# A change to a kernel

A Trainium2 kernel in raw Bass. Each change is traced through the code before it is run; then its result is given, and at the end why.

## The inputs

From the reference program:

~~~python
D_MODEL = 1024
BATCH = 1
SEQ = 512
DEPTH = 2
DEC_BATCH = 1
DEC_SEQ = 256
PAST_LEN = 128
GRID_W = 64
N_BRANCH = 3
BRANCH_WIDTH = D_MODEL // 2
ROPE_THETA = 10000.0
EPS = 1e-6
NEG = -1e30
A_QK_DIM = 64
A_V_DIM = 2 * A_QK_DIM
A_HEADS = BRANCH_WIDTH // A_V_DIM
A_QK_WIDTH = 2 * A_HEADS * A_QK_DIM
Q_BLOCK = 128
B_HEAD_DIM = 64
B_HEADS = BRANCH_WIDTH // B_HEAD_DIM
NA_KH = 8
NA_KW = 16
C_GROUPS = ((128, 1), (512, 4), (2048, 16))
C_HEAD_DIM = 128
C_HEADS_PER_GROUP = BRANCH_WIDTH // C_HEAD_DIM
C_HEADS = len(C_GROUPS) * C_HEADS_PER_GROUP
C_QKV_WIDTH = C_HEADS * C_HEAD_DIM
C_QBLOCK = 64
COL_A_Q = 0
COL_A_K = COL_A_Q + A_QK_WIDTH
COL_A_V = COL_A_K + A_QK_WIDTH
COL_B_Q = COL_A_V + BRANCH_WIDTH
COL_B_K = COL_B_Q + BRANCH_WIDTH
COL_B_V = COL_B_K + BRANCH_WIDTH
COL_C_Q = COL_B_V + BRANCH_WIDTH
COL_C_K = COL_C_Q + C_QKV_WIDTH
COL_C_V = COL_C_K + C_QKV_WIDTH
COL_Z = COL_C_V + C_QKV_WIDTH
COL_G = COL_Z + N_BRANCH * BRANCH_WIDTH
def setup_inputs(seed: int = 0) -> dict:
    key = jax.random.key(seed)
    ks = jax.random.split(key, 22)
    f32 = jnp.float32
    def nrm(k, shape, s):
        return jax.random.normal(k, shape, f32) * s
    def gain(k, shape):
        return 1.0 + 0.02 * jax.random.normal(k, shape, f32)
    return {
        'x_prompt': nrm(ks[0], (BATCH, SEQ, D_MODEL), 1.0),
        'x_sample': nrm(ks[1], (DEC_BATCH, DEC_SEQ, D_MODEL), 1.0),
        'c_prompt': nrm(ks[2], (BATCH, D_MODEL), 1.0),
        'c_sample': nrm(ks[3], (DEC_BATCH, D_MODEL), 1.0),
        'ln_g': gain(ks[4], (DEPTH, D_MODEL)),
        'w_ada': nrm(ks[5], (DEPTH, D_MODEL, 3 * D_MODEL), D_MODEL ** -0.5),
        'b_ada': nrm(ks[6], (DEPTH, 3 * D_MODEL), 0.02),
        'w_in': nrm(ks[7], (DEPTH, D_MODEL, IN_WIDTH), D_MODEL ** -0.5),
        'qn_a': gain(ks[8], (DEPTH, A_QK_DIM)),
        'kn_a': gain(ks[9], (DEPTH, A_QK_DIM)),
        'lam_q1': nrm(ks[10], (DEPTH, A_QK_DIM), 0.1),
        'lam_k1': nrm(ks[11], (DEPTH, A_QK_DIM), 0.1),
        'lam_q2': nrm(ks[12], (DEPTH, A_QK_DIM), 0.1),
        'lam_k2': nrm(ks[13], (DEPTH, A_QK_DIM), 0.1),
        'subln_a': gain(ks[14], (DEPTH, A_V_DIM)),
        'qn_b': gain(ks[15], (DEPTH, B_HEAD_DIM)),
        'kn_b': gain(ks[16], (DEPTH, B_HEAD_DIM)),
        'rpb_b': nrm(ks[17], (DEPTH, B_HEADS, 2 * NA_KH - 1, 2 * NA_KW - 1), 0.1),
        'qn_c': gain(ks[18], (DEPTH, C_HEAD_DIM)),
        'kn_c': gain(ks[19], (DEPTH, C_HEAD_DIM)),
        'w_br': nrm(ks[20], (DEPTH, N_BRANCH, BRANCH_WIDTH, D_MODEL), BRANCH_WIDTH ** -0.5),
        'w_out': nrm(ks[21], (DEPTH, D_MODEL, D_MODEL), D_MODEL ** -0.5),
    }
def setup_inputs(seed=0):
    import zlib
    import numpy as np
    out = dict(_drawn_inputs(seed))
    spreads = {}
    factors = {'ln_g': 6.128,
     'qn_a': 8.0,
     'kn_a': 8.0,
     'lam_q1': 8.0,
     'lam_k1': 8.0,
     'lam_q2': 16.746,
     'lam_k2': 4.44,
     'subln_a': 8.0,
     'qn_b': 8.0,
     'kn_b': 8.0,
     'rpb_b': 8.0,
     'qn_c': 8.0,
     'kn_c': 8.0}
    for name, (base, spread) in spreads.items():
        noise = np.random.default_rng([zlib.crc32(name.encode()), seed]).standard_normal(out[name].shape)
        drawn = base * np.exp(spread * noise) if base else spread * noise
        out[name] = __import__('jax').numpy.asarray(drawn.astype(out[name].dtype))
    for name, factor in factors.items():
        out[name] = (out[name] * factor).astype(out[name].dtype)
    return out
~~~

## The kernel

This version passes the check below. Parts that the changes do not touch are left out, as marked.

~~~python
from contextlib import ExitStack
import math
import numpy as np
import concourse.bass as bass
from concourse import mybir
F32 = mybir.dt.float32
F32R = mybir.dt.float32r
BF16 = mybir.dt.bfloat16
U16 = mybir.dt.uint16
ALU = mybir.AluOpType
ACT = mybir.ActivationFunctionType
AX = mybir.AxisListType
P = 128
D = 1024
DEPTH = 2
SEQ, DEC = 512, 256
TOK = SEQ + DEC
# ... lines 18 to 20 left out
TILES = TOK // P
# ... lines 22 to 28 left out
HEADS = 4
# ... lines 30 to 49 left out
MERGE_ORDER = ("C", "A", "B")
PARKED = ("A", "B")
GROUP_ORDER = (("C", 0), ("zA", 0), ("C", 1), ("zA", 1), ("C", 2), ("zB", 0), ("C", 3),
               ("A", 0), ("A", 1), ("zB", 1), ("A", 2), ("A", 3),
               ("B", 0), ("B", 1), ("B", 2), ("B", 3))
PRODUCTS = (("R", "T1", "S1"), ("P", "W11", "X11"), ("Q", "T2", "S2"), ("R", "W22", "S4"), ("Q", "T3", "S3"),
            ("P", "W21", "X12"), ("Q", "T4", "X22"))
PLACE = {w: i for i, (_, w, _) in enumerate(PRODUCTS)}
# ... lines 58 to 88 left out
def layer_units(l):
    out = []
    def head(kind, h, g=0):
        for t in range(TILES):
            out.append(("q", l, kind, h, g, t))
    for kind in "AB":
        for h in range(HEADS):
            head(kind, h)
    for h in range(HEADS):
# ... lines 98 to 106 left out
LAYER_UNITS = [layer_units(l) for l in range(DEPTH)]
UNITS = [u for units in LAYER_UNITS for u in units]
AT = {u: n for n, u in enumerate(UNITS)}
STRIPS = [(0, s) for s in range(24)] + [(1, s) for s in range(FIRST, 24)]
DOTS = [(*s, g) for s in STRIPS for g in range(2)]
LAST_DOT = {l: (l, 23, 1) for l in range(DEPTH)}
# ... lines 113 to 123 left out
ALL_GROUPS = [g for l in range(DEPTH) for g in groups_of(l)]
# ... lines 125 to 139 left out
def last_group(g):
    return group_after(g) is None
# ... lines 142 to 147 left out
MOVES = {("B", 3, 0, 4): range(0, 4), ("B", 3, 0, 5): range(4, 7), ("C", 0, 0, 0): range(7, KC + 1)}
# ... lines 149 to 152 left out
def opened(u):
    if u[0] == "q":
# ... lines 155 to 157 left out
        if g == 0 and kind in "BC" and h == 0:
            return (l, "A" if kind == "B" else "B", 3, t)
# ... lines 160 to 166 left out
OPENED = [opened(u) for u in UNITS]
ATT = [a for a in OPENED if a is not None]
AT_TILE = {a: n for n, a in enumerate(OPENED)}
ATT_AT = {a: n for n, a in enumerate(ATT)}
assert len(ATT) == len(set(ATT)) == DEPTH * 3 * HEADS * TILES
def narrow(a):
    return a[1] == "C" and a[3] < GROUPS[0][1]
def by_rows(a):
    return a[1] == "A" or narrow(a)
def b_groups(l):
    return [AT[u] for u in ([("q", l, "B", h, 0, t) for h in range(1, HEADS) for t in (1, 3, 5)]
                            + [("q", l, "C", 0, 0, t) for t in (1, 3, 5)] + [("q", l, "C", 0, 1, t) for t in (1, 3)])]
def paired(a):
    return a[1] == "B"
# ... lines 181 to 184 left out
def steps():
    out = [{} for _ in range(6)]
    for n, a in enumerate(OPENED):
        if a is None:
            continue
        at = [n, n + 1, n + 2] * 2
        if paired(a):
            groups, p = b_groups(a[0]), 3 * a[2] + a[3] // 2
            at = groups[p:p + 3] + [g + a[3] % 2 for g in groups[p:p + 3]]
        for d, i in zip(out, at):
# ... lines 195 to 209 stand in the diff
TURNED = turned_events()
TURNED_BEFORE = {e: next((b for b in reversed(TURNED[:n]) if b[0] == e[0]), None)
                 for n, e in enumerate(TURNED)}
def pieces_of(u):
    if u[0] == "q":
        return [("q", *u[1:5], half) for half in range(2)]
# ... lines 216 to 219 left out
for _n, _u in enumerate(UNITS):
    for _p in pieces_of(_u):
        FIRST_USE.setdefault(_p, _n)
        LAST_USE[_p] = _n
# ... lines 224 to 242 left out
FIRST_PIECES = [[p for p in PIECES if p[:3] == ("q", l, "A") and p[3] < 2] for l in range(DEPTH)]
BY_NORM = [p for pieces in FIRST_PIECES for p in pieces]
def split_slots():
    out, before = {}, 0
# ... lines 247 to 250 left out
        before = max(before + 1, free + 1, AT[LAYER_UNITS[p[1]][0]] + 8, min(free + 3, FIRST_USE[p] - 3))
# ... lines 252 to 259 left out
def dot_hosts(l, n):
    busy = range(AT["q", l, "B", 3, 0, 4], AT["q", l, "C", 0, 0, 2] + 1)
    free = [i for i in range(AT["q", l, "A", 1, 0, 2], AT["q", l, "C", 0, 0, 0] + MIX_FROM) if i not in LOW_IN and i not in busy]
    return free[len(free) - n:]
DOT_AT = {d: n for l in range(DEPTH) for d, n in zip([d for d in DOTS if d[0] == l], dot_hosts(l, sum(d[0] == l for d in DOTS)))}
assert len(DOT_AT) == len(DOTS)
DOTS_IN = {}
for _d, _n in DOT_AT.items():
    DOTS_IN.setdefault(_n, []).append(_d)
def strips_after():
    out, s = {}, 0
    for p in PIECES:
        if p[0] != "q" or p[5] != 1 or BEFORE_IN_SLOT[p] is None:
            continue
        now = LAST_USE[BEFORE_IN_SLOT[p]] + 1
        while s < len(STRIPS) and STRIPS[s][0] == p[1] and AT["q", p[1], "A", 1 + p[1], 0, 0] <= now:
# ... lines 276 to 278 left out
            out.setdefault(p, []).append(s)
# ... lines 280 to 285 left out
def mix_units():
    first, out = [], {}
    for at in range(MIX_FROM, 72):
        first += [at] * (2 if at in MIX_TWICE else 1)
    for at, piece in zip(first, MIX_PIECES):
        out.setdefault(at, []).append(piece)
    assert len(first) == len(MIX_PIECES)
# ... lines 293 to 303 left out
    def at(self, event):
        return self.sem, self.value[event]
    def inc(self, event):
        assert self.order[self.told] == event, (self.order[self.told], event)
        self.told += 1
        return self.sem, self.unit
def build(nc, x_in, c_in, w, w_gate, w_branch, w_strip, w_first, rows, cols, ada_first, rpb, ident_in, sum_in, rope_a, rope_c, mask_c, mask_s, mask_b, lam_c, y):
    ctx = ExitStack()
    with ctx:
        place = [16512]
        t_at = {}
        def sb(name, shape, dt=F32, offset=None):
            size = int(np.prod(shape[1:])) * (2 if dt == U16 else 4)
            at = place[0] if offset is None else offset
            t = nc.alloc_sbuf_tensor_at(name, shape, dt, offset=at)
            if offset is None:
                place[0] += -(-size // 32) * 32
            t_at[name] = at
            return t
# ... lines 323 to 326 left out
        for b in range(RING):
            w_hi.append(sb(f"w_hi{b}", [P, PIECE], F32R))
            w_lo.append(sb(f"w_lo{b}", [P, PIECE], F32R))
            w_raw.append(sb(f"w_raw{b}", [P, PIECE], F32, t_at[f"w_lo{b}"]))
# ... lines 331 to 337 left out
        for b, name in enumerate(("yz_hi", "yz_lo"), RING):
            w_hi.append(sb(f"w_hi{b}", [P, PIECE], F32R, t_at[name]))
            w_lo.append(sb(f"w_lo{b}", [P, PIECE], F32R, t_at[name] + 4 * PIECE))
            w_raw.append(sb(f"w_raw{b}", [P, PIECE], F32, t_at[name] + 4 * PIECE))
# ... lines 342 to 361 left out
        probs_t = sb("probs_t", [P, 768])
        square = sb("square", [P, 256])
        gained = sb("gained", [P, 256])
        turned = sb("turned", [P, 256])
# ... lines 366 to 372 stand in the diff
        sq_new = [sb(f"sq_new{b}", [P, 512], F32, mix_at[5] + 4 * 512 * b) for b in range(3)]
        sq_sum = [sb("sq_sum_p", [P, SEQ], F32, t_at["crossed"]), sb("sq_sum_s", [P, DEC], F32, t_at["probs1"] + 4 * 128)]
        assert mix_at[4] + 4 * HK * HALF + 4 * HALF <= t_at["probs0"] and mix_at[5] + 4 * HK * HALF <= t_at["crossed"]
        mix_hi, mix_lo = ([sb(f"mix_{part}{i}", [P, HK, HALF], F32R, mix_at[2 * i + n]) for i in range(3)]
# ... lines 377 to 399 left out
        yz_kept = nc.dram_tensor("yz_kept", (DEPTH * len(PARKED), P, HK, TOK), F32, kind="Internal").ap()
        parked = nc.dram_tensor("parked", (DEPTH * len(PARKED), P, HK, TOK), F32, kind="Internal").ap()
        silu_rows = nc.dram_tensor("silu_rows", (P, KC, 2), F32, kind="Internal").ap()
        ident = sb("ident", [P, P])
# ... lines 404 to 406 left out
        cos_a = sb("rope_a_sb", [P, 2, TILES, 32])
        cos_c = sb("rope_c_sb", [P, 2, TILES, 64])
# ... lines 409 to 412 left out
        lamc = sb("lam_c_sb", [P, DEPTH + 1, 2])
# ... lines 414 to 432 left out
        rden = sb("rden", [P, 4, 2])
# ... lines 434 to 436 left out
        y_ss = sb("y_ss", [P, 3])
        assert place[0] <= nc.sbuf_usable_end, (place[0], nc.sbuf_usable_end)
# ... lines 439 to 442 left out
        ps_pt = pt("ps_pt", 2)
        ps_pv = pt("ps_pv", 1)
# ... lines 445 to 449 left out
        def heads_first(u):
            return u in LAYER_UNITS[u[1]][:TILES]
# ... lines 452 to 455 left out
        layers = range(DEPTH)
        items = [u for u in UNITS if u[0] == "q"]
        roped = [u for u in items if u[2] != "B"]
        zs = [u for u in UNITS if u[0] == "z"]
        kept_zs = [u for u in zs if u[3] < DRAIN - 1]
        bias_parts = [(l, h, part) for l in range(DEPTH) for h in range(HEADS) for part in range(4)]
        halves = [(l, n) for l in range(DEPTH) for n in range(2 * KC)]
# ... lines 463 to 478 left out
        rel_p_in = tally("rel_p_in", [(l, h) for l in layers for h in range(HEADS)], unit=16 * 2)
        rel_s_in = tally("rel_s_in", [(l, h) for l in layers for h in range(HEADS)], unit=16 * 4)
# ... lines 481 to 523 left out
        turned_t = tally("turned_t", TURNED)
        turned_out = tally("turned_out", TURNED)
        score_ready = tally("score_ready", ATT)
        masked = tally("masked", [a for a in ATT if a[1] != "A"])
        top_ready = tally("top_ready", [a for a in ATT if a[1] != "B"])
        ntop_ready = tally("ntop_ready", ATT)
        exp_ready = tally("exp_ready", ATT)
        rden_ready = tally("rden_ready", ATT)
        mix_ready = tally("mix_ready", [a for a in ATT if a[1] == "A"])
        weight_ready = tally("weight_ready", [a for a in ATT if not narrow(a)])
        bias_ready = tally("bias_ready", bias_parts)
        pt_ready = tally("pt_ready", ATT)
        pt_act = tally("pt_act", ATT)
        v_moved = tally("v_moved", [(l, h, t) for l in layers for h in range(HEADS) for t in range(4)], unit=16 * 5)
        pv_ready = tally("pv_ready", ATT)
        y_sq = tally("y_sq", [a for a in ATT if a[1] == "A"])
        y_ln = tally("y_ln", [a for a in ATT if a[1] == "A"])
        y_rstd = tally("y_rstd", [a for a in ATT if a[1] == "A"])
        y_ready = tally("y_ready", [a for a in ATT if by_rows(a)])
        y_out = tally("y_out", [a for a in ATT if not by_rows(a)])
# ... lines 544 to 569 left out
        def gated_in(u):
            if u is None or u[0] != "z" or u[3] < DRAIN - 1:
# ... lines 572 to 590 left out
        def sum_bank(u):
            return dict(P=ps_score[:, 0:HALF], R=ps_score[:, 512:512 + HALF], Q=ps_pt[:, 0:HALF])[PRODUCTS[u[4]][0]]
# ... lines 593 to 620 left out
        def made(u, c0, c1):
            bank = bank_of(u)
            return dict(proj=ps_proj, score=ps_score, turned=ps_pt)[bank_key(u)[0]][:, bank + c0:bank + c1]
        def tile_of(kind, h, g, part, t):
            if kind == "C" and g == 2:
                return own_v[:, t % 5, :] if part == 2 else own_qk[:, t % 2, part, :]
            if kind == "B" and h >= 2 and part == 2 and t == 0:
                return own_v[:, h - 1, :]
            b = 2 if kind == "C" and g == 1 else h % 2
            return qkv[b][:, part, t * P:(t + 1) * P]
# ... lines 631 to 637 stand in the diff
            return ps_pt[:, 512:1024] if second(a) else ps_pt[:, 0:512]
        def probs_block(a, n):
            if second(a):
                return probs[0][:, 512 * (n // 2) + 256 + n % 2 * P:512 * (n // 2) + 256 + (n % 2 + 1) * P]
# ... lines 642 to 646 left out
        def blocks(kind, t):
# ... lines 648 to 650 left out
            if kind == "B":
# ... lines 652 to 656 left out
        def near(n):
            first = AT[LAYER_UNITS[UNITS[n][1]][0]]
            back = [n - i if n - i >= first else None for i in range(4)]
            return (*(None if i is None else OPENED[i] for i in back),
                    *(None if i is None else UNITS[i] for i in back[1:]))
        block = ctx.enter_context(nc.Block())
        @block.sync
        def _(sp):
# ... lines 665 to 680 left out
            def move_values(l, h, t):
                sp.wait_ge(*act_read.at(("q", l, "C", h, 0, t)))
                if h == 0:
                    sp.wait_ge(*pv_ready.at((l, "B", 2, 3)))
# ... lines 685 to 698 left out
            def load_quarters(g):
# ... lines 700 to 702 left out
                for q in QUARTERS:
# ... lines 704 to 707 left out
                    if q == "W12":
# ... lines 709 to 711 left out
                        else:
                            sp.wait_ge(*proj_ready.at(("q", g[0], "C", HEADS - 1, 2, TILES - 1)))
# ... lines 714 to 729 left out
            def load_part(g, n):
                if n == 0:
# ... lines 732 to 734 left out
                    sp.wait_ge(*pv_ready.at((g[0], "C", HEADS - 1, TILES - 1)))
# ... lines 736 to 770 left out
            for p in PIECES:
# ... lines 772 to 781 left out
                if p == PIECES[2]:
                    for k in range(3, KC - 2):
                        load_first(k)
                    for dst, src in ((ident, ident_in), (cos_a, rope_a)):
# ... lines 786 to 795 left out
                if p[0] == "q" and p[5] == 0:
                    if p[2] == "B" and p[3] > 1:
# ... lines 798 to 814 left out
        def _(pool):
# ... lines 816 to 818 left out
            def biases(l, h):
                for part, last in enumerate((2, 3, 4, 5)):
                    if h == 0:
                        pool.wait_ge(*proj_ready.at(("q", l, "A", HEADS - 1, 0, part)))
# ... lines 823 to 826 left out
                    if h > 0:
                        pool.wait_ge(*masked.at((l, "B", h - 1, last)))
# ... lines 829 to 850 left out
        def _(pe):
# ... lines 852 to 858 left out
            def claim(u):
                before = BEFORE_IN_BANK[u]
                if bank_key(u)[0] == "score" and u[1] > 0:
                    pe.wait_ge(*ntop_ready.at((u[1] - 1, "C", HEADS - 1, TILES - 1)))
                elif before is None:
# ... lines 864 to 868 left out
            def multiply(u):
# ... lines 870 to 887 left out
                if x[0] == "S" and before is None:
# ... lines 889 to 902 left out
            def first_columns(k):
# ... lines 904 to 906 left out
                columns_of(ps_pv, k % 2 * 256, 256, first_ada[k]).then_inc(*first_done.inc(k))
# ... lines 908 to 962 left out
            def mean_squares(l, half):
                c0, n = COLS[half]
                pe.wait_ge(*sq_added.at((l, last_square(l, half))))
                pe.matmul(ps_pt[:, half * 512:half * 512 + n], ones[:], sq_sum[half][:], start=True, stop=True
                          ).then_inc(*ms_ready.inc((l, half)))
            def scores(a):
# ... lines 969 to 972 left out
                pe.wait_ge(*turned_out.at(("t", last)))
                if (kind, h, t) == ("A", 0, 0):
                    pe.wait_ge(*dve_read.at(("q", l, "A", 0, 0, JOINT - 1)))
                if ATT_AT[a] and not second(a):
                    before = ATT[ATT_AT[a] - 1]
                    pe.wait_ge(*(exp_ready if before[1] == "A" else ntop_ready).at(before))
                if narrow(a):
# ... lines 980 to 994 left out
                else:
                    for m in range(2):
                        rows_ = slice(64 * m, 64 * m + 64)
                        q, k = qkv[h % 2][rows_, 0, t * P:(t + 1) * P], qkv[h % 2][rows_, 1, g0 * P:g0 * P + keys]
                        if kind == "B" and t < 4:
# ... lines 1000 to 1005 left out
            def turn_probs(a):
                kind, t = a[1], a[3]
                pe.wait_ge(*(exp_ready if narrow(a) else weight_ready).at(a))
                if a[1:] == ("A", 0, 0):
# ... lines 1010 to 1017 stand in the diff
            def values(a):
                l, kind, h, t = a
                pe.wait_ge(*pt_act.at(a))
                if ATT_AT[a] and not second(a):
                    before = ATT[ATT_AT[a] - 1]
                    pe.wait_ge(*(y_ready if by_rows(before) else y_out).at(before))
                blk = blocks(kind, t)
                if narrow(a):
                    pe.wait_ge(*v_moved.at((l, h, 3)))
                    for n in range(4):
                        _, g, vt, vc = blk[n]
                        for i in range(4):
                            op = pe.matmul(ps_pv[32 * i:32 * i + 32, 0:P],
# ... lines 1031 to 1035 left out
                if kind == "B":
                    for n in range(2):
                        for m in range(2):
# ... lines 1039 to 1041 left out
                            op = pe.matmul(ps_pv[vc, c0:c0 + P], tile_of(kind, h, g, 2, vt)[:, vc], probs_block(a, j),
                                           start=n == 0, stop=n == 1)
                else:
                    for n, (_, g, vt, vc) in enumerate(blk):
                        pt, v = probs_t[:, n * P:(n + 1) * P], tile_of(kind, h, g, 2, vt)
                        sta, mov = (pt, v) if kind == "A" else (v, pt)
                        op = pe.matmul(ps_pv[:, 0:P], sta, mov, start=n == 0, stop=n == len(blk) - 1)
                op.then_inc(*pv_ready.inc(a))
            def turn_y(a):
# ... lines 1051 to 1057 stand in the diff
                pe.wait_ge(*qk_ready.at(u))
                pe.transpose(ps_tr[:, 0:P], qk[:, 0:P], ident[:])
                op = pe.transpose(ps_tr[:, P:2 * P], qk[:, P:2 * P], ident[:])
                op.then_inc(*turned_t.inc(("t", u)))
            pe.wait_ge(ones_set, 3)
# ... lines 1063 to 1066 left out
            for n, u in enumerate(UNITS):
                l = u[1]
                a0, a1, a2, a3, u1, u2, u3 = near(n)
# ... lines 1070 to 1073 left out
                    continue
                def between(k):
                    for after, t in late_turns.get(at, ()):
                        if k == after:
                            turn_unit(("q", l, "A", 0, 0, t))
# ... lines 1079 to 1090 stand in the diff
                            turn_unit(u2)
                    if u == ("q", l, "C", 0, 0, 0) and k < KC - 1:
                        pe.wait_ge(*hi_moved.at((l, k + 2)))
                        pe.wait_ge(*lo_moved.at((l, k + 2)))
                    if u == ("q", l, "A", 0, 0, JOINT) and k < KC - 1:
                        pe.wait_ge(*lo_ready.at((l, 1, k + 1)))
                    if u[0] == "q" and u[5] == 0 and k == 3:
                        pe.wait_ge(*w_lo_ready.at(pieces_of(u)[1]))
                if u[0] == "s":
# ... lines 1100 to 1154 left out
                if l + 1 < DEPTH and u == output_unit(l, PROMPT_OUT + 1):
                    mean_squares(l + 1, 0)
        @block.scalar
        def _(act):
# ... lines 1159 to 1180 left out
            def copy_first(k):
# ... lines 1182 to 1184 left out
                act.activation(first_row[:, k % 2, :], ps_pv[:, k % 2 * 256:k % 2 * 256 + 256],
                               ACT.Copy).then_inc(*first_copied.inc(k))
            def roots(l, half):
                c0, n = COLS[half]
                act.wait_ge(*ms_ready.at((l, half)))
                act.activation(rstd_all[:, c0:c0 + n], ps_pt[:, c0:c0 + n], ACT.Ln,
# ... lines 1191 to 1229 left out
            def move_high(l, n):
                act.wait_ge(*proj_ready.at(("q", l, "B", 3, 0, 3)))
# ... lines 1232 to 1235 left out
            def turn_out(u):
                act.wait_ge(*turned_t.at(("t", u)))
# ... lines 1238 to 1242 left out
                if kind == "C" and g == 0 and t < 4:
# ... lines 1244 to 1247 left out
                    act.activation(bass.AP(v.tensor, v.offset + 112, [v.ap[0], [TOK - 112, 2], [1, 16]]),
                                   src[:, :, 112:P], ACT.Copy).then_inc(*turned_out.inc(("t", u)))
                    return
                if kind == "B" and t < 4:
                    first, step = (((t - 1) * P + 64, P - 64) if t in (1, 2) else (3 * P, -3 * P) if t == 0
# ... lines 1253 to 1256 left out
                    act.activation(dst[:, 1, :], ps_tr[:, P:2 * P], ACT.Copy).then_inc(*turned_out.inc(("t", u)))
                    return
                act.activation(dst, ps_tr[:, 0:256].rearrange("p (a b) -> p a b", a=2),
                               ACT.Copy).then_inc(*turned_out.inc(("t", u)))
            def turn_out_y(a):
                l, kind, h, t = a
                act.wait_ge(*turned_t.at(("y", a)))
                if kind == "C":
                    may_store(l, "B")
                dst, src = y_t[:, h, t * P:(t + 1) * P], turned_y(a)
                if kind == "A" and t < 4:
                    v = y_t[:, h, :]
                    dst = bass.AP(v.tensor, v.offset + 4 * t, [v.ap[0], [1, 4], [P, 4], [16, 8]])
                    src = src.rearrange("p (x r k) -> p x r k", x=4, r=4)
                act.activation(dst, src, ACT.Copy,
                               scale=sub_gain[:] if kind == "A" else 1.0).then_inc(*turned_out.inc(("y", a)))
            def may_store(l, kind):
                act.wait_ge(*park_done.at((l, kind)))
            def park(l, kind):
                last = (l, kind, HEADS - 1, TILES - 1)
                if kind == "A":
                    act.wait_ge(*turned_out.at(("y", last)))
# ... lines 1279 to 1281 left out
            def take_y(a):
# ... lines 1283 to 1293 left out
                else:
                    act.activation(y_t[:, h, t * P:(t + 1) * P], ps_pv[:, c1:c1 + P], ACT.Copy).then_inc(*y_out.inc(a))
            def take(u):
                bank, l = bank_of(u), u[1]
                act.wait_ge(*proj_ready.at(u))
                if u[0] == "q":
# ... lines 1300 to 1311 left out
                    if kind == "B" and h >= 2 and t > 0 or (kind, h, g) == ("C", 0, 0) and t >= 4:
                        act.wait_ge(*pv_ready.at((l, "B", h - 2 if kind == "B" else 2, 3 if t < 4 else 5)))
                    dst = v_new[:, t, :] if kind == "C" and g == 0 and t < 4 else tile_of(kind, h, g, 2, t)
                    act.activation(dst, made(u, 256, 384), ACT.Copy).then_inc(*act_read.inc(u))
                else:
                    i = u[3]
                    m = COLS[i % 2][1]
                    if i in (2, 3):
                        act.wait_ge(*pt_ready.at((l, "C", HEADS - 1, TILES - 4 + i)))
# ... lines 1321 to 1337 left out
            def copy_probs(a):
                n = min(512, len(blocks(a[1], a[3])) * P)
                act.wait_ge(*pt_ready.at(a))
                if ATT_AT[a]:
                    act.wait_ge(*pv_ready.at(ATT[ATT_AT[a] - (2 if second(a) else 1)]))
# ... lines 1343 to 1345 left out
                else:
                    act.activation(probs_t[:, 0:n], ps_pt[:, 0:n], ACT.Copy).then_inc(*pt_act.inc(a))
            def exps(a):
                kind, t = a[1], a[3]
                n = ATT_AT[a]
# ... lines 1351 to 1364 left out
            def y_rstds(a):
                n = ATT_AT[a]
                act.wait_ge(*pv_ready.at(a))
                act.wait_ge(*rden_ready.at(a))
                act.activation(square[:, 0:P], ps_pv[:, 0:P], ACT.Square, scale=rden[:, n % 4, 0:1],
                               accum_out=y_ss[:, 0:1]).then_inc(*y_sq.inc(a))
                act.wait_ge(*y_sq.at(a))
                act.activation(y_ss[:, 1:2], y_ss[:, 0:1], ACT.Ln, bias=eps[:],
                               scale=1.0 / P).then_inc(*y_ln.inc(a))
                act.wait_ge(*y_ln.at(a))
                act.activation(y_ss[:, 2:3], y_ss[:, 1:2], ACT.Exp, scale=-0.5).then_inc(*y_rstd.inc(a))
# ... lines 1376 to 1440 left out
            def s_high(g, c):
                i = PLACE[c]
                act.wait_ge(*(combo_ready.at((g, c)) if c in COMBOS else quarter_in[c].at(g)))
                if c == "T4" and group_before(g) is None:
# ... lines 1445 to 1450 left out
            def mix_high(l, m):
# ... lines 1452 to 1454 left out
                else:
                    act.wait_ge(*pv_ready.at((l, "C", HEADS - 1, TILES - 1)))
# ... lines 1457 to 1461 left out
            def begin_output(l):
                out_high(l, OUT_ORDER[-1])
                if l + 1 < DEPTH:
# ... lines 1465 to 1468 left out
                if l + 1 < DEPTH:
                    lambda_exp(l + 1)
            def finish_output(u):
# ... lines 1472 to 1475 left out
                if l + 1 < DEPTH:
# ... lines 1477 to 1488 left out
            for n, u in enumerate(UNITS):
                l = u[1]
                a0, a1, a2, a3, u1, u2, u3 = near(n)
# ... lines 1492 to 1496 left out
                if u == ("q", l, "C", 0, 0, 0):
                    for i in MOVES[u[2:]]:
                        move_high(l, i)
                if u1 is not None and (u1[0] == "q" or u1[0] == "z" and u1[3] < DRAIN - 1):
# ... lines 1501 to 1508 stand in the diff
                    if a[1] == "A":
                        y_rstds(a)
                    elif not by_rows(a):
                        take_y(a)
                for a in COPIED.get(n, ()):
                    copy_probs(a)
                if u2 is not None and u2[0] == "q":
                    turn_out(u2)
                if u[0] == "z" and u[3] == DRAIN:
                    act.preload_act_table_set("silu_and_others")
                    for i in range(DRAIN - 1):
                        curve_kept(("z", l, "C", i))
                if u1 is not None and u1[0] == "z" and u1[3] >= DRAIN - 1:
                    take(u1)
                for kind in PARKED:
                    if n == PARK_IN[l, kind]:
# ... lines 1525 to 1534 left out
                if u1 is not None and u1[0] == "s":
# ... lines 1536 to 1539 left out
                if u[0] in "sb":
                    g, at = group_unit(u), u[4] + (0 if u[0] == "s" else len(PRODUCTS))
                    if group_before(g) is None:
# ... lines 1543 to 1562 left out
                if u == ("z", l, "C", 2) and l + 1 < DEPTH:
# ... lines 1564 to 1566 left out
                if u1 is not None and u1[0] == "b" and u[0] == "o":
# ... lines 1568 to 1570 left out
                if u[0] == "q" and u[2] == "B":
                    for i in MOVES.get(u[2:], ()):
                        move_high(l, i)
                if u1 is not None and u1[0] == "o":
                    finish_output(u1)
                if u[0] == "o" and l + 1 < DEPTH:
# ... lines 1577 to 1579 left out
            for p in range(2 * KC - 3, 2 * KC):
                act.wait_ge(*y_kept[p % 3].at((DEPTH - 1, p)))
        @block.vector
        def _(dve):
# ... lines 1584 to 1591 left out
            dve.tensor_tensor(c_wide[:, :, 0:2], c_silu[:], c_t[:], ALU.mult).then_inc(c_ready, 1)
            mod_steps = [0] * DEPTH
# ... lines 1594 to 1596 left out
            def prepare_rows(l):
# ... lines 1598 to 1602 left out
                after(dve.tensor_tensor(lam_prod[:], lv[:, :, 0, :], lv[:, :, 1, :], ALU.mult))
                dve.wait_ge(*row_in.at(l))
                for kind, d in (("A", 64), ("B", 64), ("C", 128)):
                    r0 = ROW_GAIN[kind]
                    q, k = row[:, r0:r0 + P], row[:, r0 + P:r0 + 2 * P]
                    after(dve.tensor_scalar(q, q, float(d) ** -0.5, -0.5 / d, ALU.mult, ALU.mult))
                    after(dve.tensor_scalar(k, k, -0.5 / d, None, ALU.mult))
                dve.wait_ge(*mod_step.at((l, 0)))
                dve.tensor_reduce(lam[:, 0:2], lam_prod[:], AX.X, ALU.add).then_inc(*lam_sums.inc(l))
            def prepare_lambda(l):
# ... lines 1613 to 1621 left out
                after(dve.tensor_tensor(sub_gain[:], col[:, COL_SUB:COL_SUB + 1], lamrow[:, 1:2], ALU.mult))
                dve.wait_ge(*mod_step.at((l, mod_steps[l] - 1)))
                dve.tensor_tensor(lam[:, 3:4], lam[:, 2:3], lamrow[:, 0:1], ALU.subtract).then_inc(*lam_ready.inc(l))
            def scale_gain(l):
# ... lines 1626 to 1628 left out
                dve.scalar_tensor_tensor(out=gain[:], in0=mod[:, 8:16, :], scalar=1.0, in1=lng, op0=ALU.add,
                                         op1=ALU.mult).then_inc(*mod_ready.inc((l, 0)))
            def first_gain(k):
# ... lines 1632 to 1641 left out
                dve.scalar_tensor_tensor(out=gain[:, k, :], in0=mod[:, 8 + k, :], scalar=1.0, in1=lng, op0=ALU.add,
                                         op1=ALU.mult).then_inc(*mod_ready.inc((0, k)))
                dve.wait_ge(*mod_ready.at((0, k)))
            def add_squares(l, n):
# ... lines 1646 to 1648 left out
                same = [i for i in range(2, n) if squared(l, i)[1] == half]
                if same:
                    dve.wait_ge(*sq_added.at((l, same[-1])))
                dve.tensor_tensor(sq_sum[half][:], sq_sum[half][:], sq_new[n % 3][:, 0:m], ALU.add
                                  ).then_inc(*sq_added.inc((l, n)))
            def normed_chunk(l, half, k):
# ... lines 1655 to 1657 left out
                dve.scalar_tensor_tensor(out=normed[:, slot_of("A", half, k), c0:c0 + n],
                                         in0=merged[:, k, c0:c0 + n],
                                         scalar=gain[:, k, half:half + 1], in1=rstd_all[:, c0:c0 + n],
                                         op0=ALU.mult, op1=ALU.mult).then_inc(*xn_ready.inc((l, half, k)))
# ... lines 1662 to 1711 left out
            def item_begin(u):
# ... lines 1713 to 1723 left out
                dve.tensor_tensor(gained[:], made(u, 0, 256), gains, ALU.mult).then_inc(*dve_read.inc(u))
                if kind in ROPE:
# ... lines 1726 to 1731 left out
                    dve.tensor_tensor(turned[:].rearrange("p (s h d) -> p s h d", h=2, d=hd),
                                      gained[:].rearrange("p (s h d) -> p s h d", h=2, d=hd), cos, ALU.mult
                                      ).then_inc(*cos_done.inc(u))
                    dve.tensor_tensor(crossed[:].rearrange("p (s h d) -> p s h d", h=2, d=hd), swapped, sin, ALU.mult
                                      ).then_inc(*sin_done.inc(u))
            def item_end(u):
# ... lines 1738 to 1742 left out
                dve.scalar_tensor_tensor(out=y1, in0=squares_of(u), scalar=d * EPS, in1=y0, op0=ALU.add,
                                         op1=ALU.mult).then_inc(*newton_step.inc((u, 0)))
# ... lines 1745 to 1751 left out
                dve.tensor_tensor(y2, y1, y0, ALU.mult).then_inc(*newton_step.inc((u, 1)))
# ... lines 1753 to 1756 left out
                dve.scalar_tensor_tensor(out=y3, in0=y2, scalar=-3.0 * d, in1=y0, op0=ALU.add,
                                         op1=ALU.mult).then_inc(*newton_step.inc((u, 2)))
                src = turned if kind in ROPE else gained
                r = bass.AP(y3.tensor, y3.offset, [y3.ap[0], [1, segs], [0, d]])
                if u != items[0]:
                    dve.wait_ge(*turned_t.at(("t", items[items.index(u) - 1])))
# ... lines 1763 to 1765 left out
                dve.tensor_tensor(qk[:].rearrange("p (s d) -> p s d", s=segs),
                                  src[:].rearrange("p (s d) -> p s d", s=segs), r, ALU.mult
                                  ).then_inc(*qk_ready.inc(u))
            def tops(a):
                l, kind, h, t = a
                n = ATT_AT[a]
# ... lines 1772 to 1776 left out
                if paired(a) and ATT_AT[a]:
                    dve.wait_ge(*pt_ready.at(ATT[ATT_AT[a] - 2]))
# ... lines 1779 to 1781 left out
                elif kind == "B":
# ... lines 1783 to 1804 left out
                if kind != "B":
# ... lines 1806 to 1808 left out
                dve.tensor_scalar(dst, src, -1.0, None, ALU.mult).then_inc(*ntop_ready.inc(a))
            def divisors(a):
                l, kind, h, t = a
                i = ATT_AT[a]
# ... lines 1813 to 1815 left out
                dve.reciprocal(rden[:, i % 4, 0:n], den[:, i % 4, 0:n]).then_inc(*rden_ready.inc(a))
                dve.wait_ge(*rden_ready.at(a))
                if narrow(a):
                    return
                if kind != "A":
                    for m in range(n):
                        part = probs[i % 2][:, 512 * m:512 * m + keys] if kind == "B" else probs[i % 2][:, 0:keys + 256]
                        op = dve.tensor_scalar(part, part, rden[:, i % 4, m:m + 1], None, ALU.mult)
                    op.then_inc(*weight_ready.inc(a))
                else:
                    dve.scalar_tensor_tensor(out=mix[:, i % 4, :], in0=rden[:, i % 4, 1:2], scalar=lam[:, 3:4],
                                             in1=den[:, i % 4, 0:1], op0=ALU.mult, op1=ALU.mult
                                             ).then_inc(*mix_ready.inc(a))
                    dve.wait_ge(*mix_ready.at(a))
                    pr = probs[i % 2]
                    dve.scalar_tensor_tensor(out=pr[:, 0:keys], in0=pr[:, 512:512 + keys],
                                             scalar=mix[:, i % 4, 0:1], in1=pr[:, 0:keys], op0=ALU.mult,
# ... lines 1833 to 1849 stand in the diff
                if (s, r) == (0 if l == 0 else FIRST, 0):
                    dve.wait_ge(*rows_in.at(l))
                if r == 0:
                    dve.wait_ge(*strip_in[n % 3].at(n))
                if r == 1:
# ... lines 1855 to 1858 left out
                dve.tensor_tensor_reduce(dot_prod[:], strips[n % 3][:], c_rows[:, :, r], 1.0,
                                         col[:, COL_ADA + 2 * s + r:COL_ADA + 2 * s + r + 1], ALU.mult, ALU.add,
                                         mod[:, s, r:r + 1]).then_inc(*dot_done.inc((l, s, r)))
            def gate(u):
# ... lines 1863 to 1866 left out
                if by_rows(last):
                    dve.wait_ge(*turned_out.at(("y", last)))
                else:
                    dve.wait_ge(*y_out.at(last))
                dve.tensor_tensor(swish_of(u), swish_of(u), y_t[:, i // 2, c0:c0 + m], ALU.mult
# ... lines 1872 to 1878 left out
            def move_low(l, n):
                dve.wait_ge(*proj_ready.at(("q", l, "B", 3, 0, 3)))
# ... lines 1881 to 1884 left out
            def merge(u):
# ... lines 1886 to 1894 left out
                if kind == MERGE_ORDER[0]:
                    if u[3:] == (0, 0):
                        dve.wait_ge(*mix_lo_ready.at((l, MIX_LO_ORDER[-1])))
                    dve.scalar_tensor_tensor(out=out, in0=sig_of[BLOCKS[u[4]]][:], scalar=1.0,
                                             in1=ps_proj[:, bank:bank + HALF], op0=ALU.add, op1=ALU.mult
# ... lines 1900 to 1902 left out
                dve.scalar_tensor_tensor(out=new, in0=sig_of[BLOCKS[u[4]]][:], scalar=1.0,
                                         in1=ps_proj[:, bank:bank + HALF], op0=ALU.add, op1=ALU.mult
# ... lines 1905 to 1937 left out
            def swish_y(g, block_):
                dve.wait_ge(*y_part_in.at((g, block_)))
                dve.wait_ge(*gated.at((g, block_)))
                dve.tensor_tensor(z_sig[block_][:], z_sig[block_][:], y_part[:], ALU.mult).then_inc(*yz_part.inc((g, block_)))
            def combine(g, c):
# ... lines 1943 to 1947 left out
                if c == "T1":
                    dve.wait_ge(*quarter_in["W12"].at(g))
                    dve.wait_ge(*quarter_in["W11"].at(g))
                    first, second_ = w12, s_raw[PLACE["W11"]]
                if c == "T2":
                    dve.wait_ge(*quarter_in["W22"].at(g))
                    dve.wait_ge(*combo_ready.at((g, "T1")))
                    first, second_ = s_raw[PLACE["W22"]], s_raw[PLACE["T1"]]
                if c == "T3":
                    first, second_ = s_raw[PLACE["W22"]], w12
                if c == "T4":
                    dve.wait_ge(*quarter_in["W21"].at(g))
                    dve.wait_ge(*combo_ready.at((g, "T2")))
                    first, second_ = s_raw[PLACE["W21"]], s_raw[PLACE["T2"]]
                dve.tensor_tensor(s_raw[PLACE[c]][:], first[:], second_[:], ALU.subtract
# ... lines 1963 to 2007 left out
            def begin_output(l):
# ... lines 2009 to 2011 left out
                dve.tensor_scalar(mod[:, 16:24, :], mod[:, 16:24, :], 0.5, None, ALU.mult).then_inc(*gate_halved.inc(l))
# ... lines 2013 to 2021 left out
            def finish_output(u):
# ... lines 2023 to 2030 left out
                dve.scalar_tensor_tensor(out=merged[:, f, c0:c0 + m], in0=ps_proj[:, bank:bank + m],
                                         scalar=mod[:, 16 + f, half:half + 1], in1=x_old[p % 3][:, 0:m],
                                         op0=ALU.mult, op1=ALU.add).then_inc(*dve_read.inc(u))
# ... lines 2034 to 2051 left out
            for n, u in enumerate(UNITS):
                l = u[1]
                a0, a1, a2, a3, u1, u2, u3 = near(n)
# ... lines 2055 to 2156 left out
def _masks():
# ... lines 2158 to 2163 left out
    place = (32 * (a[:, None] // 32 + np.arange(2)) - 16)[:, :, None, None] + np.arange(32)
# ... lines 2165 to 2183 left out
def _ada_groups(w_ada):
    strips = np.stack([_strip(w_ada[1 if l == 1 or s < FIRST else 0], s * P).transpose(2, 0, 1).reshape(P, D)
                       for l, s in STRIPS])
    first = np.stack([np.concatenate([_strip(w_ada[0], f * P) for f in (k, KC + k)], axis=2) for k in range(KC)])
# ... lines 2188 to 2202 left out
    for p, at in STORED.items():
# ... lines 2204 to 2265 left out
~~~

## The check

Each version is built for the chip and then run in the instruction-level simulator with its race detector on. The run must end, and the outputs must be finite and agree with the reference within bounds. A version can fail by a data race, a semaphore race, a deadlock, NaN or inf, wrong values, a read of memory that it has not written, or a refusal by the build. The simulator fills memory that was never written with NaN and refuses most reads of bytes that still belong to an earlier tile.

## Change 1, to the kernel above

~~~diff
--- before.py
+++ after.py
@@ -195,15 +195,19 @@
             d.setdefault(i, []).append(a)
     return out
 SCORED, CROSSED, VALUED, TOPPED, COPIED, TAKEN = steps()
-PARK_IN = {(l, "A"): AT_TILE[l, "A", HEADS - 1, TILES - 1] + 3 for l in range(DEPTH)}
+PARK_IN = {(l, "A"): AT_TILE[l, "A", HEADS - 1, TILES - 1] + 4 for l in range(DEPTH)}
 PARK_IN.update({a[:2]: n for n, taken in TAKEN.items() for a in taken if a[1:] == ("B", HEADS - 1, TILES - 1)})
 SWISHED_IN, KEPT_IN = ({AT[("s", *g, 0)] + d: [(g, m)] for g in SWISHED for d, m in zip(at, BLOCKS)}
                        for at in (SWISH_Y_AT, KEEP_AT))
+Y_TURNED = {}
+for _n, _a in enumerate(OPENED):
+    if _a is not None and by_rows(_a):
+        Y_TURNED[_n + (4 if _a[1] == "A" else 3)] = _a
 def turned_events():
     out = []
     for n, u in enumerate(UNITS):
-        if n >= 3 and OPENED[n - 3] is not None and by_rows(OPENED[n - 3]):
-            out.append(("y", OPENED[n - 3]))
+        if n in Y_TURNED:
+            out.append(("y", Y_TURNED[n]))
         if n >= 2 and UNITS[n - 2][0] == "q":
             out.append(("t", UNITS[n - 2]))
     return out
@@ -366,7 +370,7 @@
         crossed = sb("crossed", [P, 256])
         qk = sb("qk", [P, 256])
         y_tok = sb("y_tok", [P, P])
-        place[0] += 4 * P
+        y_tok_a = sb("y_tok_a", [P, P])
         y_part = sb("y_part", [P, HALF], F32, t_at["qk"] + 4 * P)
         assert t_at["y_part"] >= t_at["crossed"] + 4 * HALF and t_at["y_part"] + 4 * HALF <= place[0]
         mix_at.append(t_at["probs_t"])
@@ -631,7 +635,12 @@
         def keys_of(kind, t):
             return 256 if kind in "BC" else GROUPS[group_of(t)][2]
         def turned_y(a):
-            return ps_pt[:, 512:512 + P]
+            return ps_pv[:, 2 * P:3 * P] if a[1] == "A" else ps_pt[:, 512:512 + P]
+        def y_tok_of(a):
+            return y_tok_a if a[1] == "A" and a[3] % 2 == 1 else y_tok
+        def y_tok_before(a):
+            same = [b for b in ATT[:ATT_AT[a]] if by_rows(b) and y_tok_of(b) is y_tok_of(a)]
+            return same[-1] if same else None
         def score_at(a, m):
             return 512 * m + (256 if second(a) else 0)
         def crossed_probs(a):
@@ -1010,8 +1019,6 @@
                     pe.wait_ge(*dve_read.at(("q", a[0], "A", 0, 0, TILES - 1)))
                 if ATT_AT[a] and not second(a):
                     pe.wait_ge(*pt_act.at(ATT[ATT_AT[a] - 1]))
-                if a[1:] == ("B", 0, 1):
-                    pe.wait_ge(*turned_out.at(("y", (a[0], "A", HEADS - 1, TILES - 1))))
                 for n, (c0, *_rest) in enumerate(blocks(kind, t)):
                     op = pe.transpose(crossed_probs(a)[:, n * P:(n + 1) * P], probs[ATT_AT[a] % 2][:, c0:c0 + P], ident[:])
                 op.then_inc(*pt_ready.inc(a))
@@ -1051,7 +1058,7 @@
                 if TURNED_BEFORE[("y", a)]:
                     pe.wait_ge(*turned_out.at(TURNED_BEFORE[("y", a)]))
                 pe.wait_ge(*y_ready.at(a))
-                pe.transpose(turned_y(a), y_tok[:], ident[:]).then_inc(*turned_t.inc(("y", a)))
+                pe.transpose(turned_y(a), y_tok_of(a)[:], ident[:]).then_inc(*turned_t.inc(("y", a)))
             def turn_unit(u):
                 if TURNED_BEFORE[("t", u)]:
                     pe.wait_ge(*turned_out.at(TURNED_BEFORE[("t", u)]))
@@ -1079,12 +1086,12 @@
                     if k == (4 if u == ("q", l, "C", 0, 0, 0) else late_groups.get(at, 1)):
                         for a in SCORED.get(n, ()):
                             scores(a)
-                        if a3 is not None and a3[1] == "A":
-                            turn_y(a3)
+                        if n in Y_TURNED and Y_TURNED[n][1] == "A":
+                            turn_y(Y_TURNED[n])
                         for a in VALUED.get(n, ()):
                             values(a)
-                        if a3 is not None and narrow(a3):
-                            turn_y(a3)
+                        if n in Y_TURNED and narrow(Y_TURNED[n]):
+                            turn_y(Y_TURNED[n])
                         for a in CROSSED.get(n, ()):
                             turn_probs(a)
                         if u2 is not None and u2[0] == "q" and at not in late_turns:
@@ -1501,8 +1508,8 @@
                     take(u1)
                 if u1 is not None and u1[0] == "q":
                     rstds(u1)
-                if a3 is not None and by_rows(a3):
-                    turn_out_y(a3)
+                if n in Y_TURNED:
+                    turn_out_y(Y_TURNED[n])
                 for a in TOPPED.get(n, ()):
                     exps(a)
                 for a in TAKEN.get(n, ()):
@@ -1833,17 +1840,16 @@
                                              op1=ALU.add).then_inc(*weight_ready.inc(a))
             def scale_y(a):
                 n = ATT_AT[a]
-                rows_before = [b for b in ATT[:n] if by_rows(b)]
-                if rows_before:
-                    dve.wait_ge(*turned_t.at(("y", rows_before[-1])))
+                if y_tok_before(a) is not None:
+                    dve.wait_ge(*turned_t.at(("y", y_tok_before(a))))
                 if narrow(a):
                     dve.wait_ge(*pv_ready.at(a))
                     dve.wait_ge(*rden_ready.at(a))
-                    dve.tensor_scalar(y_tok[:], ps_pv[:, 0:P], rden[:, n % 4, 0:1], None, ALU.mult
+                    dve.tensor_scalar(y_tok_of(a)[:], ps_pv[:, 0:P], rden[:, n % 4, 0:1], None, ALU.mult
                                       ).then_inc(*y_ready.inc(a))
                     return
                 dve.wait_ge(*y_rstd.at(a))
-                dve.tensor_scalar(y_tok[:], ps_pv[:, 0:P], rden[:, n % 4, 0:1], y_ss[:, 2:3],
+                dve.tensor_scalar(y_tok_of(a)[:], ps_pv[:, 0:P], rden[:, n % 4, 0:1], y_ss[:, 2:3],
                                   ALU.mult, ALU.mult).then_inc(*y_ready.inc(a))
             def dot(l, s, r):
                 n = STRIPS.index((l, s))
~~~

### Trace

1. The diff, hunk by hunk.
   - `PARK_IN` for A moves from +3 to +4. `Y_TURNED` maps unit to tile, +4 for A and +3 for narrow C. `turned_events` uses it, which reorders the tallies `turned_t` and `turned_out`.
   - The 512-byte gap after `y_tok` becomes `y_tok_a`.
   - `turned_y` of A moves from `ps_pt[:, 512:640]` to `ps_pv[:, 256:384]`. `y_tok_of` picks `y_tok_a` for odd A tiles, and `y_tok_before` finds the previous user of the same buffer.
   - The wait on `turned_out` at ("B", 0, 1) in `turn_probs` is removed.
   - `turn_y`, the PE loop, the ACT loop and `scale_y` follow the new names.

2. Space. `y_tok_a` is [128,128] F32, 4*128 = 512 bytes, exactly what `place[0] += 4 * P` reserved. Later addresses do not move, and the `y_part` assert sees the same `place[0]`.

3. `y_part` starts at `qk` + 512 and runs past `y_tok`, so can it reach `y_tok_a`? With HALF = 384 it would hold 1536 bytes: the upper half of `qk`, `y_tok` and `y_tok_a`. The loads in `load_part` start after `pv_ready` of (C, 3, 5). The last read of `y_tok_a` in a layer is the transpose of (A,3,5), much earlier on PE, and matmuls complete in program order. The next layer's write is `scale_y`, after `swish_y` on the same engine and after many semaphores downstream of it. The overlay does not meet a live tile.

4. Tally order. (A,3,5) opens at q B 0 0 5, so its key is four units on, q B 1 0 3. (A,0,0) opens with q A 1 0 0, index 6 of a layer, so its key is index 10. A and narrow C keys lie heads apart, so no dictionary entry is overwritten. `turned_events` lists "y" before "t" in a unit. PE calls `turn_y` before `turn_unit(u2)`, and ACT calls `turn_out_y` before `turn_out(u2)`. `late_turns` concerns only units A 0 0 t, turned well before index 10 if its contents (not printed) match the old order, in which index 9 already carried a "y". The asserts in `inc` hold on the printed lines.

5. Two-deep buffer. For consecutive A tiles i, PE at unit N issues scores(N), turn_y(N-4), values(N-2).
   - First trip: (A,0,0) in layer 0 has no predecessor in `y_tok`, and (A,0,1) none in `y_tok_a`.
   - Middle trip: (A,1,2) waits `turned_t` of (A,1,0), and (A,2,0) waits for (A,1,4). Six tiles per head keep the alternation across heads.
   - Last: (A,3,5) waits for (A,3,3). The first narrow C waits for (A,3,4), and (A,0,0) of layer 1 waits for the last narrow C.
   Every overwrite waits for the transpose that read the same buffer. The buffer is fully written by `tensor_scalar` before `y_ready`.

6. Can the waits close a cycle? values(N-2) waits `y_ready` of N-3. That `scale_y` waits `turned_t` of N-5, issued on PE in unit N-1 before values(N-3). turn_y(N-4) waits `y_ready` of N-4 and `turned_out` of N-5, which ACT issues in unit N-1. All point backward. The DVE position of `scale_y` is left out, but its new wait is on an older event than before.

7. Bytes of `ps_pv[:, 256:384]`. Values of A use columns 0:128. Successive A transposes are ordered by `TURNED_BEFORE`, the previous "y". `first_columns` used 256:512 for odd k, but its copies feed the first gains and thus all projections. B values use `c0`, whose definition is left out and may reach 256. The first B values come at q B 1 0 5, two units after (A,3,5) is turned, and wait `pt_act`. ACT does that `copy_probs` at q B 1 0 3, after `turn_out_y` in the same unit. ACT is strict FIFO with completion carried by the later increment, so that read is closed whichever columns B takes.

8. Accumulation bits. The transpose clears bits for its bank and quadrants. Each `values` call runs its whole start/stop chain without another PE instruction between, so no group is open when `turn_y` executes.

9. Does the bank itself collide? At unit N, turn_y(N-4) writes bank `ps_pv` while `y_rstds(N-3)` or `scale_y(N-3)` may read columns 0:128. scores(N) waits `exp_ready` of N-1, which ACT issues before `y_rstds(N-3)`, and a `turned_out` that for most tiles is older still. For most tiles no printed wait orders these. Likewise `turn_out_y(N-4)` can read 256:384 while values(N-2) writes 0:128. The Trainium skill's PSUM page says two engines in one bank and quadrant collide even at disjoint columns. This is a real hardware exposure.

10. Does the check count it? The kernel that passes shows the same sharing in shape. `first_columns` alternates `k % 2 * 256` within the one bank of `ps_pv`, which pays only if one half is copied while the other is written. `score_at` puts the second tile 256 columns on in the same bank, and values of a second tile skip the wait for the first's `y_out`. The waits in `first_columns`, `tops` and `take_y` are partly left out, so this suggests a byte-based detector without proving it. The question stays partly open.

11. The removed wait. It protected `ps_pt[:, 512:640]` of (A,3,5) from the second crossing of (B,0,1). A no longer writes there. Narrow C still does, but layer 1's (B,0,1) comes after a whole output phase, and `TURNED_BEFORE` chains later "y" events behind `turned_out` of those tiles. Nothing else hung on that wait.

12. Parking. ACT's `park` at +4 waits `turned_out` of (A,3,5), incremented by `turn_out_y` earlier in the same unit. The first B store into `y_t` comes at +6 behind `park_done`, so the shift leaves it room. Operands are legal: PE fp32 transpose into PSUM, ACT read from PSUM.

13. Weighing. By bytes every new access is ordered. The riskiest is the write to `ps_pv[:, 256:384]` beside reads of columns 0:128: its own bytes are closed by `pe.wait_ge(*turned_out.at(TURNED_BEFORE[("y", a)]))`, but the bank is not. A failure, if any, would be a bank conflict on that access. The existing half-bank sharing makes a pass the likelier forecast.

Verdict before the run: it passes the check (chance of passing: 69 in 100).

### Result

The version failed with a data race.

~~~text
PsumBankConflict: PSUM bank conflict (core 0): PE WRITE(ps_pv) and the earlier Activation READ(ps_pv) both use PSUM bank 6, partitions 0-31, and nothing orders them: the earlier instruction is Activation instruction #130 and engine PE is only synchronized with Activation instructions through #129.
Prior Instruction I-17641 : ACT Activation wait:S[rden_ready]>=2 out=[dt.float32@square_109_set:[[256, 128], [1, 128]], dt.float32@y_ss_205_set:[[3, 128], [1, 1]]] in=[dt.float32@ps_pv_set:[[512, 128], [1, 128]], 0, dt.float32@rden_201_set+2:[[8, 128], [1, 1]], 0] func=ActivationFunctionType.Square  update:S[y_sq]++1
Current Instruction I-1812 :  PE Matmult wait:S[y_ready]>=1 out=[dt.float32@ps_pv_set+256:[[512, 128], [1, 128]]] in=[dt.float32@ident_172_set:[[128, 128], [1, 128]], dt.float32@y_tok_114_set:[[128, 128], [1, 128]]] start_tensor_calc=True stop_tensor_calc=True is_transpose=True tile_size=(128, 128) tile_position=(0, 0)  update:S[turned_t]++1
~~~

## Trying a fix

Step 9 found this: PE's transpose of (A,0,0), waiting `y_ready` 1, writes `ps_pv+256` in bank 6 while the ACT Square of (A,0,1), waiting `rden_ready` 2, reads that bank. Restoring `ps_pt` in `turned_y` separates them; the (B,0,1) guard must then return.

~~~diff
--- before.py
+++ after.py
@@ -636,5 +636,5 @@
             return 256 if kind in "BC" else GROUPS[group_of(t)][2]
         def turned_y(a):
-            return ps_pv[:, 2 * P:3 * P] if a[1] == "A" else ps_pt[:, 512:512 + P]
+            return ps_pt[:, 512:512 + P]
         def y_tok_of(a):
             return y_tok_a if a[1] == "A" and a[3] % 2 == 1 else y_tok
@@ -1020,4 +1020,6 @@
                 if ATT_AT[a] and not second(a):
                     pe.wait_ge(*pt_act.at(ATT[ATT_AT[a] - 1]))
+                if a[1:] == ("B", 0, 1):
+                    pe.wait_ge(*turned_out.at(("y", (a[0], "A", HEADS - 1, TILES - 1))))
                 for n, (c0, *_rest) in enumerate(blocks(kind, t)):
                     op = pe.transpose(crossed_probs(a)[:, n * P:(n + 1) * P], probs[ATT_AT[a] % 2][:, c0:c0 + P], ident[:])
~~~

A's crossings stay in the first bank of `ps_pt`, so the turned tile has the second alone until (B,0,1). That crossing falls in q B 1 0 3, the unit that also turns (A,3,5). PE issues the transpose first, and ACT calls `turn_out_y` before `copy_probs`, so the restored wait should not close a cycle. The later turn and both `y_tok` buffers remain. Left-out DVE ordering carries the remaining risk; a pass is likely. Chance of passing: 84 in 100.

The patched version passed the check.

The run confirms that the reported conflict is gone and that no other hides behind it in the simulator; the version was not run on a chip. This is a cure: A's turned tile no longer shares a bank with its values. It gives up the move into `ps_pv` and the removal of the `turned_out` wait, so (B,0,1)'s crossing again waits for ACT's read of (A,3,5)'s turned tile. The later turn and both `y_tok` buffers stay. The restored wait was not tested alone.

## Why change 1 failed

The deciding rule is the Trainium skill's PSUM page: two engines must be ordered by bank and quadrant, even at disjoint columns. Before the change the turned tile had the second bank of `ps_pt`, and the wait at ("B", 0, 1) kept the paired crossing off it.

A chip would be exposed too: on overlap the page reports `PSUM_COLLISION` and mostly wrong reads.

The trace in hindsight. Step 9 had the exact pair and its missing order. Step 10 went wrong. It took `k % 2 * 256` in `first_columns` and the skipped wait for second tiles as signs of a "byte-based detector". Using two halves of a bank proves nothing about overlap in time, since other waits can order the engines. It was an argument from passing code against the hardware rule that step 9 had just cited. Step 13 then weighed a pass by bytes, where the unit of conflict is the bank and quadrant.

Step 9's second exposure, `turn_out_y(N-4)` reading while `values(N-2)` writes, is likely real as well, though the message does not name it. The patched version lacks it, because its turn is in `ps_pt`.

To carry over. When a change moves a PSUM result into spare columns of a bank in use, list every engine's access to that whole bank and find the waits that order each pair of accesses from different engines that share a quadrant, counting disjoint columns as a conflict. Sharing of a bank in the passing kernel does not show that unordered sharing is accepted.
